# A change to a kernel

A Trainium2 kernel in Tile. Each change is traced through the code before it is run; then its result is given, and at the end why.

## The inputs

From the reference program:

~~~python
D_MODEL = 1024
BATCH = 1
SEQ = 512
DEPTH = 1
GRID_W = 64
CTX_LEN = 256
NA_HEAD_DIM = 64
N_NA_HEADS = (D_MODEL // 2) // NA_HEAD_DIM
NA_WIDTH = N_NA_HEADS * NA_HEAD_DIM
NA_WIN_H = 8
NA_WIN_W = 16
NA_QBLOCK_W = 16
NA_KSPAN_W = NA_QBLOCK_W + NA_WIN_W
ROPE_BASE = 10000.0
HG_DK = 128
HG_DV = 128
N_HG_HEADS = (D_MODEL // 2) // HG_DV
HG_KEY_WIDTH = N_HG_HEADS * HG_DK
HG_WIDTH = N_HG_HEADS * HG_DV
HG_CHUNK = 32
MIX_WIDTH = NA_WIDTH + HG_WIDTH
IN_COLS = 3 * NA_WIDTH + 3 * HG_KEY_WIDTH + 2 * HG_WIDTH
N_EXPERTS = 16
EC_CAPACITY_FACTOR = 2
D_EXPERT = ((8 * D_MODEL // 3 + 63) // 64) * 64
RMS_EPS = 1e-6
kernel_name = 'hybrid_na_hgrn2_ec_diffusion_block'
_drawn_inputs = setup_inputs
def setup_inputs(seed: int = 0) -> dict:
    key = jax.random.key(seed)
    ks = jax.random.split(key, 19)
    nrm = jax.random.normal
    d = D_MODEL
    f32 = jnp.float32
    return {
        'x': nrm(ks[0], (BATCH, SEQ, d), f32),
        'c': nrm(ks[1], (BATCH, d), f32),
        'ctx': nrm(ks[2], (BATCH, CTX_LEN, d), f32),
        'c_ctx': nrm(ks[3], (d,), f32),
        'w_mod': 0.5 * d ** -0.5 * nrm(ks[4], (DEPTH, d, 6 * d), f32),
        'b_mod': 0.01 * nrm(ks[5], (DEPTH, 6 * d), f32),
        'g_pre1': 1.0 + 0.05 * nrm(ks[6], (DEPTH, d), f32),
        'g_post1': 1.0 + 0.05 * nrm(ks[7], (DEPTH, d), f32),
        'g_pre2': 1.0 + 0.05 * nrm(ks[8], (DEPTH, d), f32),
        'g_post2': 1.0 + 0.05 * nrm(ks[9], (DEPTH, d), f32),
        'w_in': d ** -0.5 * nrm(ks[10], (DEPTH, d, IN_COLS), f32),
        'w_out': MIX_WIDTH ** -0.5 * nrm(ks[11], (DEPTH, MIX_WIDTH, d), f32),
        'na_rpb': 0.1 * nrm(ks[12], (DEPTH, N_NA_HEADS, 2 * NA_WIN_H - 1, 2 * NA_WIN_W - 1), f32),
        'hg_lb_logits': 0.5 * nrm(ks[13], (DEPTH + 1, HG_KEY_WIDTH), f32),
        'hg_norm': 1.0 + 0.05 * nrm(ks[14], (DEPTH, HG_DV), f32),
        'w_router': d ** -0.5 * nrm(ks[15], (DEPTH, d, N_EXPERTS), f32),
        'w_gate': d ** -0.5 * nrm(ks[16], (DEPTH, N_EXPERTS, d, D_EXPERT), f32),
        'w_up': d ** -0.5 * nrm(ks[17], (DEPTH, N_EXPERTS, d, D_EXPERT), f32),
        'w_down': D_EXPERT ** -0.5 * nrm(ks[18], (DEPTH, N_EXPERTS, D_EXPERT, d), f32),
    }
def setup_inputs(seed=0):
    import zlib
    import numpy as np
    out = dict(_drawn_inputs(seed))
    spreads = {}
    factors = {'g_post2': 3.807, 'na_rpb': 3.149}
    for name, (base, spread) in spreads.items():
        noise = np.random.default_rng([zlib.crc32(name.encode()), seed]).standard_normal(out[name].shape)
        drawn = base * np.exp(spread * noise) if base else spread * noise
        out[name] = jnp.asarray(drawn.astype(out[name].dtype))
    for name, factor in factors.items():
        out[name] = (out[name] * factor).astype(out[name].dtype)
    return out
~~~

## The kernel

This version passes the check below. Parts that the changes do not touch are left out, as marked.

~~~python
from contextlib import ExitStack
import numpy as np
import concourse.bass as bass
import concourse.tile as tile
from concourse import mybir
from concourse._compat import with_exitstack
F32 = mybir.dt.float32
F32R = mybir.dt.float32r
BF16 = mybir.dt.bfloat16
U32 = mybir.dt.uint32
I32 = mybir.dt.int32
AF = mybir.ActivationFunctionType
OP = mybir.AluOpType
PSUM = bass.MemoryType.PSUM
D = 1024
KT = D // 128
SEQ = 512
CTX = 256
NT = SEQ + CTX
# ... lines 20 to 23 left out
NE = 16
CAP = 64
# ... lines 26 to 28 left out
COLS = {"qn": 0, "kn": 512, "vn": 1024, "qh": 1536, "zf": 2048, "zb": 2560, "ih": 3072, "gh": 3584}
C_ID = 0
C_IOTA = 128
C_WIN = C_IOTA + 64
C_RC = C_WIN + 96
# ... lines 34 to 53 left out
    for v, (j, c0) in enumerate(((0, 0), (1, 8), (3, 32))):
# ... lines 55 to 61 left out
    same = s // CH == k // CH
# ... lines 63 to 78 left out
    return np.stack(m, axis=1).astype(np.float32)
# ... lines 80 to 83 left out
def moe_block(ctx: ExitStack, tc: tile.TileContext, I, out, dbg=None):
    nc = tc.nc
    dbg = dbg or {}
    V, S, G, T = nc.vector, nc.scalar, nc.gpsimd, nc.tensor
    def pool(name, bufs=1, side=None, space=None):
# ... lines 89 to 100 left out
    def big(shape, name, dt=F32):
        return heap.tile(list(shape), dt, name=name, tag="h8", bufs=NSLOT)
# ... lines 103 to 105 left out
    def mmt(shape=(128, 512)):
        return pst(shape, "mm", 2)
    def aux(shape=(128, 512)):
        return pst(shape, "aux", 4)
    def otl(shape=(128, 512)):
        return pst(shape, "o", 2)
    side, side2 = [], []
    def tick(n=1, of=side):
        for _ in range(n):
            while of:
                try:
                    next(of[0])
                    break
                except StopIteration:
                    of.pop(0)
    def slot(n=3):
        tick(n)
        tick(1, side2)
    def drain():
        while side2:
            tick(1, side2)
        while side:
            tick()
    cst_cm, cst = pool("cst", side="left")
    cc = cst.tile([128, C_RC], F32, name="cc")
# ... lines 131 to 133 left out
    ident = cc[:, C_ID:C_ID + 128]
# ... lines 135 to 152 left out
    def rnorm_of(ss0, ss1, rs):
        V.tensor_scalar(rs, ss0, ss1, D * EPS, op0=OP.add, op1=OP.add)
        G.tensor_tensor(rs, rs, pm05[:, 0:1], op=OP.pow)
    def rstd_of(ss, rs, n, of=D):
# ... lines 157 to 175 left out
    raws, wparts = {}, {}
    def load(u):
        if u < len(ulist):
            name, half = ulist[u]
            c0 = COLS[name] + 256 * half
            raws[u] = big((128, KT, 256), "wraw")
            nc.sync.dma_start(raws[u], I["w_in"][c0 // 256])
    def split(u, k0=0, k1=KT):
        if u < len(ulist):
            if k0 == 0:
                wparts[u] = big((128, KT, 256), "whi", F32R), big((128, KT, 256), "wlo", F32R)
            hi, lo = (w[:, k0:k1] for w in wparts[u])
            raw = raws[u][:, k0:k1]
# ... lines 189 to 202 left out
    junk = ep.tile([128, D], F32, name="junk")
    def mean_x(i):
        S.activation(junk, xt[i], AF.Square, accum_out=ss[:, i:i + 1])
# ... lines 206 to 225 left out
    xT = ep.tile([128, KT, NT], F32, name="xT")
# ... lines 227 to 287 left out
    def modulated(s, ks, t0, t1):
        for k in ks:
            x = xT[:, k, t0:t1]
            hi, lo = hT(0, k, t0, t1), hT(1, k, t0, t1)
# ... lines 292 to 383 left out
    def mod_rest(rows):
        for b in range(2):
            part = big((128, 2048), "part")
# ... lines 387 to 418 left out
    at = []
# ... lines 420 to 432 left out
    def hgrn_head(h, fks, q, v):
        X = {}
        for d in range(2):
            X[d] = {}
        for d in range(2):
# ... lines 438 to 445 left out
            V.tensor_tensor_scan(out=bc, data0=one_r, data1=bc, initial=0.0, op0=OP.mult, op1=OP.add)
        yield
        for d in range(2):
            x, bb = X[d], X[d]["bb"]
            x["ee"] = ee = t2k("ee")
            S.activation(ee, bb[:, 0:512], AF.Exp)
            x["kd"] = kd = gp.tile([128, NT], F32, name="kd", bufs=2)
            S.activation(kd[:, 0:512], bb[:, 0:512], AF.Exp, scale=-1.0)
            last = 512 if d else 767
            S.activation(kd[:, 512:768], bb[:, 512:768], AF.Exp, scale=-1.0, bias=bb[:, last:last + 1])
        yield
        for d in range(2):
            x, fk = X[d], fks[d]
            ee, kd = x["ee"], x["kd"]
            x["qx"] = qx = gp.tile([128, 4, 224], F32, name="qx", bufs=2)
# ... lines 461 to 464 left out
            e = gp.tile([128, 4, 4], F32, name="e", bufs=2)
            pre = gp.tile([128, 4, 4], F32, name="pre", bufs=2)
            suf = gp.tile([128, 4, 4], F32, name="suf", bufs=2)
            x["dt"] = dt_ = gp.tile([128, 4], F32, name="dt", bufs=2)
# ... lines 469 to 471 left out
            G.tensor_mul(chunks(ke), chunks(kd[:, 0:512]),
                         e.rearrange("p t i -> p (t i)")[:, :, None].to_broadcast([128, 16, CH]))
            q0v = q0.rearrange("p t (i c) -> p t i c", c=CH)
            i2 = sorted([o[2], o[3]])
            for n, i in enumerate(i2):
                pi = i + 1 if d else i - 1
                G.tensor_mul(qx[:, :, o2 + CH * n:o2 + CH * n + CH], q0v[:, :, i, :],
                             e[:, :, pi, None].to_broadcast([128, 4, CH]))
            n3 = i2.index(o[3])
            G.tensor_mul(qx[:, :, o3:o3 + CH], qx[:, :, o2 + CH * n3:o2 + CH * n3 + CH],
                         e[:, :, o[1], None].to_broadcast([128, 4, CH]))
# ... lines 483 to 487 left out
            G.tensor_mul(chunks(kt), chunks(ke),
                         suf.rearrange("p t i -> p (t i)")[:, :, None].to_broadcast([128, 16, CH]))
# ... lines 490 to 495 left out
            for t in range(4):
                G.tensor_mul(chunks(qt)[:, 4 * t:4 * t + 4], q0v[:, t],
                             pre[:, t, :, None].to_broadcast([128, 4, CH]))
            yield
        order = [[0, 1, 2, 3], [3, 2, 1, 0]]
        for d in range(2):
            x = X[d]
            pA = aux((128, 4, 128))
            for t in range(4):
                T.matmul(pA[:, t], x["kd"][:, t * 128:(t + 1) * 128], x["q0"][:, t], start=True, stop=True)
            V.copy_predicated(at[d], maskf[d][:, None, :].to_broadcast([128, 4, 128]), pA)
            yield
        for d in range(2):
            x = X[d]
            x0 = 0 if d else 32
            groups = ((0, 0, 32), (32, 0, 64), (96, 0, 96)) if d else ((0, 32, 96), (96, 64, 64), (160, 96, 32))
            for t2 in range(2):
                pX = aux((128, 2, 192))
                for i in range(2):
                    t = 2 * t2 + i
                    T.matmul(pX[:, i], x["ke"][:, t * 128:(t + 1) * 128], x["qx"][:, t, x0:x0 + 192],
                             start=True, stop=True)
                for src, dst, n in groups:
                    V.copy_predicated(at[d][:, 2 * t2:2 * t2 + 2, dst:dst + n],
                                      maskx[d][:, None, src:src + n].to_broadcast([128, 2, n]),
                                      pX[:, :, src:src + n])
                yield
        for d in range(2):
            x = X[d]
            pT = aux((128, 3, 128))
            for n, t in enumerate(order[d][:3]):
                T.transpose(pT[:, n], x["kt"][:, t * 128:(t + 1) * 128], ident)
            pT2 = aux((128, 2, 128))
            for t in range(2):
                T.transpose(pT2[:, t], x["kd"][:, 512 + 128 * t:640 + 128 * t], ident)
            x["kT"] = kT = gp.tile([128, 5, 128], F32, name="kT", bufs=1)
            S.activation(kT[:, 0:3], pT, AF.Copy)
            S.activation(kT[:, 3:5], pT2, AF.Copy)
            yield
            pS = aux((128, 4, 128))
            T.matmul(pS[:, 3], kT[:, 3], v[:, 4], start=True, stop=False)
            T.matmul(pS[:, 3], kT[:, 4], v[:, 5], start=False, stop=True)
            for n, t in enumerate(order[d][:3]):
                T.matmul(pS[:, n], kT[:, n], v[:, t], start=True, stop=True)
            x["st"] = st = t2k("st", (128, 4, 128))
            V.tensor_copy(st[:, order[d][0]], pS[:, 3])
            for n in range(3):
                a, b = order[d][n], order[d][n + 1]
                V.scalar_tensor_tensor(st[:, b], st[:, a], x["dt"][:, a:a + 1], pS[:, n], op0=OP.mult, op1=OP.add)
# ... lines 545 to 547 left out
        po = otl((128, 4, 128))
        for t in range(4):
            T.matmul(po[:, t], both[:, t], v[:, t], start=(t == 0), stop=False, skip_group_check=True)
            for d in range(2):
                x = X[d]
                T.matmul(po[:, t], x["qt"][:, t * 128:(t + 1) * 128], x["st"][:, t], start=False, stop=(d == 1),
# ... lines 554 to 556 left out
        so = gp.tile([128, 4], F32, name="so", bufs=2)
        ro = gp.tile([128, 4], F32, name="ro", bufs=2)
        for t in range(4):
            S.activation(y[:, t], po[:, t], AF.Square, accum_out=so[:, t:t + 1])
        rstd_of(so, ro, 4, 128)
        for t in range(4):
            V.scalar_tensor_tensor(y[:, t], po[:, t], ro[:, t:t + 1], gate[:, t, h], op0=OP.mult, op1=OP.mult)
# ... lines 564 to 566 left out
        pY = aux((128, 512))
        for t in range(4):
            T.transpose(pY[:, t * 128:(t + 1) * 128], y[:, t], ident)
# ... lines 570 to 572 left out
    def hgrn_pair(pr, fk, qs, vs):
        S.preload_act_table_set("natural_log_exp_and_others")
        for f in range(2):
            yield from hgrn_head(2 * pr + f, [fk[0][f], fk[1][f]], qs[f], vs[:, :, f * 128:(f + 1) * 128])
    for pr in range(2):
# ... lines 578 to 580 left out
        for f in range(2):
            q = gp.tile([128, 4, 128], F32, name="q", bufs=4)
            p = feat(w, f, 0, 512)
            S.activation(q, p.rearrange("p (t c) -> p t c", t=4), AF.Copy)
            qs.append(q)
# ... lines 586 to 589 left out
        for t2 in range(3):
            p = mmt((128, 2, 256))
# ... lines 592 to 596 left out
        for d in range(2):
            w = begin(u)
            u += 1
            for f in range(2):
                k_ = gp.tile([128, NT], F32, name="fk", bufs=4)
                for t0, t1 in ((0, 512), (512, 768)):
                    p = feat(w, f, t0, t1)
                    S.activation(k_[:, t0:t1], p, AF.Sigmoid)
                    if t0:
                        tick(1)
# ... lines 607 to 609 left out
                V.tensor_scalar(k_, k_, omlb[:, h:h + 1], lb[:, h:h + 1], op0=OP.mult, op1=OP.add)
                fk[d].append(k_)
        side.append(hgrn_pair(pr, fk, qs, vs))
# ... lines 613 to 619 left out
        V.stream_shuffle(t2, src, mask=swap)
# ... lines 621 to 624 left out
    kvc = big((128, 2, 4, 256), "kvc")
    kctx = kvc[:, 0]
    vc = kvc[:, 1].rearrange("p a b -> p (a b)").rearrange("p (t f) -> p t f", t=2)
    for half in range(2):
        w = begin(u)
        u += 1
        for f in range(2):
            hp = 2 * half + f
            p = feat(w, f, 0, 512)
            t1, t2 = rope(p, t2k)
            G.tensor_add(krot[:, hp], t1, t2)
            slot()
            p = feat(w, f, 512, 768)
            S.activation(kctx[:, hp], p, AF.Copy)
            tick(1)
    vd = dram([8, 8, 8, 512], F32, name="vd")
    vnat = big((128, 4, 512), "vnat")
    for half in range(2):
        w = begin(u)
        u += 1
        for t2 in range(3):
            p = mmt((128, 2, 256))
            for i in range(2):
                toks(w, (2 * t2 + i) * 128, p[:, i])
            c = slice(256 * half, 256 * half + 256)
            if t2 < 2:
                V.tensor_copy(vnat[:, 2 * t2:2 * t2 + 2, c], p)
            else:
                S.activation(vc[:, :, c], p, AF.Copy)
            slot()
    for t in range(4):
        for i in range(2):
            nc.sync.dma_start(vd[:, 2 * t + i], vnat[64 * i:64 * i + 64, t])
    vnat = None
    drain()
    gate = None
    close(g_cm)
    k_cm, keep = pool("keep", side="right")
    bef = keep.tile([128, 7, 128], BF16, name="bef")
    nc.gpsimd.dma_start(bef, I["bef"])
    before = [bef[:, 3 - j:7 - j].rearrange("p b c -> p (b c)") for j in range(4)]
    n_cm, np_ = pool("na", side="right")
    ve = big((128, 4, 512), "ve")
    vo = big((128, 3, 512), "vo")
# ... lines 669 to 684 stand in the diff
            for wx, lx in ((0, 0), (1, 0), (0, 1)):
                for k in range(2):
                    T.matmul(p, lhs[lx][:, 2 * k2 + k], w[k2][wx][:, k, n * 512:(n + 1) * 512],
                             start=(m == 0), stop=(m == 11))
                    m += 1
    qb = [big((128, 4, 2, 2, 128), f"qb{i}") for i in range(2)]
    def n2k(name):
# ... lines 692 to 729 stand in the diff
    def att_b(s):
        pT = aux((128, 4, 128))
        for i in range(4):
            T.transpose(pT[:, i], s[:, i * 128:(i + 1) * 128], ident)
        sT = np_.tile([128, 4, 128], F32, name="sT", bufs=4)
        S.activation(sT, pT, AF.Copy)
        return sT
    def att_c(j, hp, sT):
        if hp == 0:
            pos[j] = otl((128, 4, 128))
        for i in range(4):
            vv = vt[j][i] if i < 2 else vc[:, i - 2]
# ... lines 742 to 763 stand in the diff
    att = attention()
    for half in range(2):
        w = begin(u)
        u += 1
        for f in range(2):
            hp = 2 * half + f
            p = feat(w, f, 0, 512)
            qs_ = n2k("qsc")
            S.activation(qs_, p, AF.Copy, scale=-0.125)
            t1, t2 = rope(qs_, n2k)
            a1, a2, a3 = (a.rearrange("p (r j q) -> p r j q", r=8, j=4) for a in (t1, t2, qs_))
            for j in range(4):
                dst = qb[j // 2][:, hp, 0, j % 2].rearrange("p (r q) -> p r q", q=16)
                G.tensor_add(dst, a1[:, :, j], a2[:, :, j])
            for i in range(2):
                dst = qb[i][:, hp, 1].rearrange("p j (r q) -> p r j q", q=16)
                S.activation(dst, a3[:, :, 2 * i:2 * i + 2], AF.Copy)
            if half:
                next(att)
            else:
                for h in (2 * f, 2 * f + 1):
                    S.activation(mhi[:, h], mixh[:, h], AF.Copy)
                    V.tensor_sub(mlo[:, h], mixh[:, h], mhi[:, h].bitcast(F32))
        if half == 0:
            mixh = None
# ... lines 789 to 794 stand in the diff
        for j in range(4):
            for n in range(2):
                p = mmt()
# ... lines 798 to 804 stand in the diff
    wo_na = []
    gx = big((128, 2, D), "gx")
    g1, xr1 = gx[:, 0], gx[:, 1]
    def modrow(v):
        return modd.rearrange("b (v h) c -> (b v) (h c)", v=2)[v:v + 1]
    def gain(t, v):
        nc.sync.dma_start(t, modrow(v).to_broadcast([128, D]))
    gain(g1, 0)
    ssT = keep.tile([128, 2, KT], F32, name="ssT")
    sh2T, s2T = ssT[:, 0], ssT[:, 1]
# ... lines 815 to 833 stand in the diff
        for n in range(2):
            c = slice(n * 512, (n + 1) * 512)
            if hp == 0:
# ... lines 837 to 854 stand in the diff
        S.activation(a, a, AF.Exp, bias=sm[:, 1:2], accum_out=sm[:, 2:3])
        if between:
            between()
        V.reciprocal(sm[:, 3:4], sm[:, 2:3])
# ... lines 859 to 871 stand in the diff
        junk = junk3[:, 0:512]
        for n, c in enumerate(halves):
            p = mmt()
            outproj(p, (nhi, nlo), wo_na, n)
            V.tensor_add(x1[:, c], p, x1[:, c])
            S.activation(junk, x1[:, c], AF.Square, accum_out=sj[:, n:n + 1])
            yield
        for c in halves:
            V.tensor_mul(x1[:, c], x1[:, c], g1[:, c])
        rnorm_of(sj[:, 0:1], sj[:, 1:2], sj[:, 2:3])
        yield
# ... lines 883 to 894 stand in the diff
    s3 = keep.tile([128, 16], F32, name="s3")
    ax3 = np_.tile([128, NE], F32, name="ax3")
    def before_last():
        nc.gpsimd.dma_start(xr3, I["xb"][384:512, :])
        yield
        for n, c in enumerate(halves):
            S.activation(junk3[:, 0:512], xr3[:, c], AF.Square, accum_out=s3[:, 14 + n:15 + n])
        V.tensor_scalar(s3[:, 13:14], s3[:, 14:15], s3[:, 15:16], D * EPS, op0=OP.add, op1=OP.add)
        for pr_ in router(xr3):
            if pr_ is None:
# ... lines 905 to 929 stand in the diff
        G.tensor_tensor(q(7), q(7), pm05[:, 0:1], op=OP.pow)
        a = affs[:, 3]
        V.scalar_tensor_tensor(a, pr_, q(2), ax3, op0=OP.mult, op1=OP.add)
        def rows_of(n):
            c = halves[n]
            V.scalar_tensor_tensor(x1[:, c], x1[:, c], q(2), xr3[:, c], op0=OP.mult, op1=OP.add)
        rows_of(0)
        V.scalar_tensor_tensor(a, a, q(7), cr, op0=OP.mult, op1=OP.add)
# ... lines 938 to 943 stand in the diff
        n = c1 - c0
        full = keep.tile([128, 512], BF16, name="cmp", bufs=1)
        for i, j in enumerate(rows):
            a = affs[:, j, e:e + 1]
            q = 256 * (i % 2) if n == 128 else 0
            junk = full[:, q:q + n]
            V.tensor_scalar(junk, row[:, c0:c1], a, 0.0, op0=OP.is_gt, op1=OP.add,
                            accum_out=rk[:, j, part:part + 1])
            junk = full[:, q + 128:q + 256] if n == 128 else junk
            V.scalar_tensor_tensor(junk, row[:, c0:c1], a, before[j][:, c0:c1], op0=OP.is_equal, op1=OP.mult,
                                   accum_out=rk[:, j, part + 1:part + 2])
    def spread(e, row, j0, j1):
# ... lines 956 to 985 stand in the diff
    gx = g1 = xr1 = x3 = xr3 = junk3 = None
    m_cm, mp = pool("moe", side="right")
    acc = []
    iota = cc[:, C_IOTA:C_IOTA + CAP]
    def one_hot(hot, rk, i, j0=0, j1=4):
        n = j1 - j0
        rt = mp.tile([128, 4], F32, name="rt", bufs=2)
        V.tensor_reduce(rt[:, 0:n], rk[:, j0:j1], axis=mybir.AxisListType.X, op=OP.add)
        V.tensor_tensor(hot[:, j0:j1, i], iota[:, None, :].to_broadcast([128, n, CAP]),
                        rt[:, 0:n, None].to_broadcast([128, n, CAP]), op=OP.is_equal)
        V.tensor_tensor(hot[:, 4 + j0:4 + j1, i], hot[:, j0:j1, i],
                        rsx[:, j0:j1, None].to_broadcast([128, n, CAP]), op=OP.mult)
    def select(e0, out):
        room = big((128, 2048), "room")
        hot = room[:, 0:1024].rearrange("p (j i c) -> p j i c", j=8, i=2)
        xT = room[:, 1024:2048].rearrange("p (k i c) -> p k i c", k=KT, i=2)
        back = mp.tile([128, 512], F32R, name="back", tag="back", bufs=2)
        gt = mp.tile([128, 2], F32, name="gt", bufs=2)
        out.append((xT, back, gt))
        def normed(k, dst, src, on_s=True):
            if on_s:
                S.activation(dst, src, AF.Identity, scale=s2T[:, k:k + 1], bias=sh2T[:, k:k + 1])
            else:
                V.tensor_scalar(dst, src, s2T[:, k:k + 1], sh2T[:, k:k + 1], op0=OP.mult, op1=OP.add)
        def gather():
            for k4 in range(2):
                pX = aux((128, 4, 2, CAP))
                for k in range(4):
                    for j in range(4):
                        T.matmul(pX[:, k], res[j][:, (4 * k4 + k) * 128:(4 * k4 + k + 1) * 128], hot[:, 4 + j],
                                 start=(j == 0), stop=(j == 3))
# ... lines 1017 to 1040 stand in the diff
                row = aux()
                rk = mp.tile([128, 4, 2], F32, name="rk", bufs=2)
                spread(e, row, 0, 4)
                ranks(e, row, rk, range(4), 0, 512, 0)
                one_hot(hot, rk, i)
            yield
# ... lines 1047 to 1053 stand in the diff
        pg = aux((128, 2))
        for j in range(4):
            T.matmul(pg, hot[:, j], affs[:, j, e0:e0 + 2], start=(j == 0), stop=(j == 3))
        V.tensor_copy(gt, pg)
        pT = aux()
        for j in range(4):
            T.transpose(pT[:, j * 128:(j + 1) * 128], hot[:, j].rearrange("p i c -> p (i c)"), ident)
        S.activation(back, pT, AF.Copy)
        if e0 + 2 == NE:
            hot2 = big((128, 4, 2, CAP), "hot2")
            for i in range(2):
                G.tensor_copy(hot2[:, :, i], hot[:, 0:4, 1])
            back2 = big((128, 512), "back2", F32R)
            gt2 = mp.tile([128, 1], F32, name="gt2")
            out.append((xT, back2, gt2))
            yield
            pg = aux((128, 1))
            for j in range(4):
                T.matmul(pg, hot2[:, j], affs[:, j, NE - 1:NE], start=(j == 0), stop=(j == 3))
            V.tensor_copy(gt2, pg)
            pT = aux()
            for j in range(4):
                T.transpose(pT[:, j * 128:(j + 1) * 128], hot2[:, j].rearrange("p i c -> p (i c)"), ident)
            S.activation(back2, pT, AF.Copy)
    cuts = [(c, min(512, DE - c)) for c in range(0, DE, 512)]
    def expert(e, xT, y, i):
        xe = [xT[:, k, i] for k in range(KT)]
        hid = mp.tile([128, 22, CAP], F32, name="hidT", bufs=1)
        def turn(c, n, sl):
            f0 = c // 128
            pT = aux((128, 4, CAP))
            nf = n // 128
            for f in range(nf):
                T.transpose(pT[:, f], sl[:, f * 128:f * 128 + 128], ident[0:64, 0:64])
            V.tensor_copy(hid[:, f0:f0 + nf], pT[:, 0:nf])
        late = None
        for ci, (c, n) in enumerate(cuts):
            ws = [], []
            for k4, m_ in ((0, 0), (0, 1), (1, 0), (1, 1)):
                nm, t = ("w_gate", "w_up")[m_], ws[m_]
                if n < 256:
                    if k4 == 0:
                        w = big((128, KT, n), nm) if e else keep.tile([128, KT, n], F32, name="wk", bufs=2)
                        nc.sync.dma_start(w, I["w_gu2"][e, m_])
                        t += [w[:, 0:4], w[:, 4:8]]
                else:
                    if c == 0 and nm == "w_gate" and e != 1:
                        w = keep.tile([128, 4, 512], F32, name="wk", bufs=2)
                    elif (c, nm, k4) in ((1536, "w_up", 0), (1536, "w_up", 1), (2048, "w_gate", 0)):
                        w = mp.tile([128, 4, 512], F32, name="wx", bufs=3)
                    else:
                        w = big((128, 4, 512), nm)
                    nc.sync.dma_start(w, I["w_gu"][e, ci, m_, k4])
                    t.append(w)
            p = mmt()
            for k in range(KT):
                for g in range(2):
                    T.matmul(p[64 * g:64 * g + 64, 0:n], xe[k], ws[g][k // 4][:, k % 4, 0:n],
                             start=(k == 0), stop=(k == KT - 1))
            if late:
                turn(*late)
            sl = mp.tile([64, 512], F32, name="sl", bufs=1)
# ... lines 1116 to 1120 left out
            tick(3 if e == NE - 1 else 1)
        if e == NE - 1:
            yield from down_last(hid, late, turn)
            return
        pd = otl()
        for f0 in range(0, 22, 2):
            w = big((128, 2, D), "w_down")
            if f0 < 20:
                nc.sync.dma_start(w, I["w_dn"][e, f0 // 2])
            else:
                w = w.rearrange("p k c -> p (k c)")[:, 0:1536]
                nc.sync.dma_start(w, I["w_dn2"][e])
            for f in range(2):
                for g in range(2):
                    if f0 + f == 21:
                        r, ww = slice(64 * g, 64 * g + 64), w[:, 1024:1536]
                    else:
                        r, ww = slice(0, 128), (w[:, f] if f0 < 20 else w)[:, g * 512:(g + 1) * 512]
# ... lines 1139 to 1142 left out
            if f0 % 4 == 2:
                tick()
        yield
        for g in range(2):
            S.activation(y[i * CAP:(i + 1) * CAP, g * 512:(g + 1) * 512], pd[64 * g:64 * g + 64], AF.Copy)
    pieces = [(0, 512), (512, 256), (768, 256)]
    def down_last(hid, late, turn):
        for q, (c0, nc_) in enumerate(pieces):
            pd = otl()
            step = 2048 // nc_
            for f0 in range(0, 20, step):
# ... lines 1154 to 1156 left out
                nc.sync.dma_start(w[:, 0:m + end * nc_ * 3 // 2], I[f"w_dl{q}"][:, f0 * nc_:f1 * nc_ + end * nc_ * 3 // 2])
                ends_ = w[:, m:]
                if f1 == 20 and not end:
                    ends_ = big((128, 2048), "w_down")
                    nc.sync.dma_start(ends_[:, 0:nc_ * 3 // 2], I[f"w_dl{q}"][:, 20 * nc_:20 * nc_ + nc_ * 3 // 2])
                for f in range(f0, f1 if f1 < 20 else 22):
                    g = f % 2
                    if f == 21:
                        for g in range(2):
                            r, h = slice(64 * g, 64 * g + 64), nc_ // 2
# ... lines 1167 to 1170 left out
                if q == 0 and f0 == 4:
                    turn(*late)
                    drain()
                    side.append(preload())
                tick(1 + (q > 0))
            yield pd[:, 0:nc_]
    def parts(dst, src, gate_):
        S.activation(dst[0], src, AF.Copy, scale=gate_)
        V.scalar_tensor_tensor(dst[1], src, gate_, dst[0].bitcast(F32), op0=OP.mult, op1=OP.subtract)
    def add_rows(j, n, back, yn):
        p = mmt()
        for i in range(2):
            T.matmul(p, back[:, j * 128:(j + 1) * 128], yn[i], start=(i == 0), stop=(i == 1))
        return acc[j][:, n * 512:(n + 1) * 512], p
    def scatter(e0, back, gt, y, r=slice(0, 2 * CAP)):
        if not acc:
            acc2 = [big((128, 2, D), f"acc{i}") for i in range(2)]
            acc.extend(acc2[j // 2][:, j % 2] for j in range(4))
        yy = big((128, 2, 2, 512), "yy", F32R)
        for n in range(2):
            for i in range(2):
                q = slice(i * CAP, (i + 1) * CAP)
# ... lines 1193 to 1195 left out
        for j in range(4):
            for n in range(2):
                a, p = add_rows(j, n, back[r], [yy[r, 0, n], yy[r, 1, n]])
# ... lines 1199 to 1205 left out
    for _ in range(2):
        next(s0)
    side.append(s0)
    for e0 in range(0, NE, 2):
        xT, back, gt = sel.pop(0)
        y = mp.tile([128, D], F32, name="y", bufs=1)
        for _ in expert(e0, xT, y, 0):
            pass
        drain()
        if e0 + 2 < NE:
            side.append(select(e0 + 2, sel))
            for _ in expert(e0 + 1, xT, y, 1):
                pass
            drain()
            side.append(scatter(e0, back, gt, y))
    side.append(scatter(NE - 2, back, gt, y, slice(0, CAP)))
    xT2, back2, gt2 = sel.pop(0)
    g2 = big((128, 2, D), "g2")[:, 0]
    gain(g2, 3)
    sums = mp.tile([128, 4, 4], F32, name="sums")
# ... lines 1226 to 1229 left out
    def preload():
        for j in range(4):
            ends.append(aux((128, 256)))
            T.matmul(ends[j], ident, acc[j][:, 768:1024], start=True, stop=False)
            yield
    def totals(q, c):
        for j in range(4):
            p = mmt((128, c.stop - c.start))
# ... lines 1238 to 1241 left out
            S.activation(o[j][:, c], a, AF.Square, accum_out=sums[:, j, q:q + 1])
            G.tensor_mul(a, a, g2[:, c])
            if q:
                V.tensor_scalar(sums[:, j, 3:4], sums[:, j, 0:1], sums[:, j, 1:2], D * EPS, op0=OP.add, op1=OP.add)
            yield
    for q, pd in enumerate(expert(NE - 1, xT, None, 1)):
        if q:
            drain()
        c = slice(pieces[q][0], sum(pieces[q]))
        parts([yl[:, 0, c], yl[:, 1, c]], pd, gt2)
        if q < 2:
            side.append(totals(q, c))
# ... lines 1254 to 1256 left out
    rsl = mp.tile([128, 4], F32, name="rsl")
    for j in range(4):
        S.activation(o[j][:, c], ends[j], AF.Square, accum_out=sums[:, j, 2:3])
# ... lines 1260 to 1263 left out
    a, b, c = slice(0, 512), slice(512, 768), slice(768, 1024)
    for j in range(4):
        r = rsl[:, j:j + 1]
        rows = slice(j * 128, (j + 1) * 128)
        S.activation(o[j][:, b], acc[j][:, b], AF.Copy, scale=r)
        G.tensor_add(o[j][:, b], o[j][:, b], res[j][:, b])
        V.scalar_tensor_tensor(o[j][:, c], ends[j], r, g2[:, c], op0=OP.mult, op1=OP.mult)
        V.scalar_tensor_tensor(o[j][:, a], acc[j][:, a], r, res[j][:, a], op0=OP.mult, op1=OP.add)
        (V if j > 1 else G).tensor_add(o[j][:, c], o[j][:, c], res[j][:, c])
# ... lines 1273 to 1278 left out
def layout(x, c, ctx, c_ctx, w_mod, b_mod, g_pre1, g_post1, g_pre2, g_post2, w_in, w_out, na_rpb,
           hg_lb_logits, hg_norm, w_router, w_gate, w_up, w_down):
    x, ctx = np.asarray(x), np.asarray(ctx)
# ... lines 1282 to 1305 left out
    for q, (c0, n) in enumerate(((0, 512), (512, 256), (768, 256))):
# ... lines 1307 to 1337 left out
~~~

## The check

Each version is built for the chip and then run in the instruction-level simulator with its race detector on. The run must end, and the outputs must be finite and agree with the reference within bounds. A version can fail by a data race, a semaphore race, a deadlock, NaN or inf, wrong values, a read of memory that it has not written, or a refusal by the build. The simulator fills memory that was never written with NaN and refuses most reads of bytes that still belong to an earlier tile. Tile gives a tile its slot at its first write; tiles of one tag take their slots in the order in which the code first writes them, while other ready work may be reordered; a deadlock over slots is found when the kernel is built.

## Change 1, to the kernel above

~~~diff
--- before.py
+++ after.py
@@ -669,16 +669,24 @@
     vblk = vd.rearrange("b r c f -> (b r c) f")
     nc.sync.dma_start(ve, vblk.rearrange("(m p) f -> p m f", p=128))
     nc.sync.dma_start(vo, vblk[64:448].rearrange("(m p) f -> p m f", p=128))
-    def wout(k2):
+    def wout_load(k2):
         raw = big((128, 2, D), "woraw")
         nc.sync.dma_start(raw, I["w_out"][k2])
+        return raw
+    def wout_split(raw, to):
         hi = big((128, 2, D), "wohi", F32R)
         lo = big((128, 2, D), "wolo", F32R)
+        to.append((hi, lo))
         for i in range(8):
             k, c = i // 4, slice(256 * (i % 4), 256 * (i % 4) + 256)
             S.activation(hi[:, k, c], raw[:, k, c], AF.Copy)
             V.tensor_sub(lo[:, k, c], raw[:, k, c], hi[:, k, c].bitcast(F32))
-        return hi, lo
+            yield
+    def wout(k2):
+        to = []
+        for _ in wout_split(wout_load(k2), to):
+            pass
+        return to[0]
     def outproj(p, lhs, w, n):
         m = 0
         for k2 in range(2):
@@ -692,38 +700,45 @@
         return np_.tile([128, 512], F32, name=name, tag="s", bufs=6)
     rpb = np_.tile([128, 8, 272], F32, name="rpb")
     nc.sync.dma_start(rpb, I["rpb"])
-    wr = np_.tile([128, KT, NE], F32, name="wr")
-    nc.sync.dma_start(wr, I["w_router"].rearrange("(k p) e -> p k e", p=128))
+    wr = np_.tile([128, KT, 32], F32, name="wr")
+    G.memset(wr, 0.0)
+    nc.sync.dma_start(wr[:, :, 0:NE], I["w_router"].rearrange("(k p) e -> p k e", p=128))
+    sel4 = np_.tile([128, NE], F32, name="sel4")
+    V.tensor_reduce(sel4, ident.rearrange("p (g c) -> p c g", g=4)[:, 0:NE], axis=mybir.AxisListType.X, op=OP.add)
     biases = [np_.tile([128, 512], F32, name=f"bias{i}") for i in range(2)]
     for b in biases:
         G.memset(b[:, 256:512], 0.0)
     vt = [[ve[:, 0], ve[:, 1]], [vo[:, 0], vo[:, 1]], [vo[:, 1], vo[:, 2]], [ve[:, 2], ve[:, 3]]]
     pos = {}
-    def att_a(j, hp):
-        c0 = (0, 8, 24, 32)[j]
+    def att_bias(j, hp):
         off = (16, 8, 8, 0)[j]
         var = (0, 1, 1, 2)[j]
         win = cc[:, C_WIN + 32 * var:C_WIN + 32 * var + 32]
-        pa = [slice(64 * g, 64 * g + 64) for g in range(2)]
         for g in range(2):
             G.tensor_sub(biases[g][:, 0:256].rearrange("p (b r c) -> p r b c", b=4, r=8),
                          win[:, None, :].to_broadcast([128, 8, 32]).rearrange("p r (b c) -> p r b c", c=8),
                          rpb[:, 2 * hp + g, off:off + 256].rearrange("p (r b c) -> p r b c", r=8, b=4))
+    def att_s(j, hp):
+        c0 = (0, 8, 24, 32)[j]
+        pa = [slice(64 * g, 64 * g + 64) for g in range(2)]
         p = [aux(), aux()]
         kw = krot[:, hp].rearrange("p (r b c) -> p b r c", r=8, b=8)[:, c0 // 8:c0 // 8 + 4]
         for g in range(2):
             T.matmul(p[g][:, 0:256], qb[j // 2][pa[g], hp, 0, j % 2], kw[pa[g]], start=True, stop=True)
         for g in range(2):
             T.matmul(p[g][:, 256:512], qb[j // 2][pa[g], hp, 1, j % 2], kctx[pa[g], hp], start=True, stop=True)
+        return p
+    def att_m(p):
         r = []
         for g in range(2):
             s = n2k("s")
             mn = np_.tile([128, 4], F32, name="mn", bufs=8)
             V.tensor_tensor_reduce(out=s, in0=p[g], in1=biases[g], op0=OP.add, op1=OP.min, scale=1.0, scalar=3e38,
                                    accum_out=mn[:, 1:2])
-            S.activation(s, s, AF.Exp, scale=-1.0, bias=mn[:, 1:2], accum_out=mn[:, 2:3])
             r.append((s, mn))
         return r
+    def att_e(s, mn):
+        S.activation(s, s, AF.Exp, scale=-1.0, bias=mn[:, 1:2], accum_out=mn[:, 2:3])
     def att_n(s, mn):
         V.reciprocal(mn[:, 3:4], mn[:, 2:3])
         V.tensor_scalar(s, s, mn[:, 3:4], None, op0=OP.mult)
@@ -742,22 +757,26 @@
             for g in range(2):
                 T.matmul(pos[j][64 * g:64 * g + 64, hp], vv[:, hp * 128 + g * 64:hp * 128 + g * 64 + 64], sT[g][:, i],
                          start=(i == 0), stop=(i == 3))
+    units = [(j, hp) for j in range(4) for hp in range(4)]
     def attention():
-        units = [(j, hp) for j in range(4) for hp in range(4)]
         A, B = {}, {}
         for n in range(len(units) + 3):
             if n < len(units):
-                A[n] = att_a(*units[n])
+                att_bias(*units[n])
+                p = att_s(*units[n])
+            if n >= 3:
+                att_c(*units[n - 3], B.pop(n - 3))
             if 0 <= n - 1 < len(units):
                 for a in A[n - 1]:
                     att_n(*a)
+            if n < len(units):
+                A[n] = att_m(p)
             if 0 <= n - 2 < len(units):
                 B[n - 2] = [att_b(a[0]) for a in A.pop(n - 2)]
-            if n >= 3:
-                j, hp = units[n - 3]
-                att_c(j, hp, B.pop(n - 3))
-                done(j, hp)
-            yield
+            if n < len(units):
+                for a in A[n]:
+                    att_e(*a)
+            yield n
     mhi = big((128, HG, 4, 128), "mhi", F32R)
     mlo = big((128, HG, 4, 128), "mlo", F32R)
     wo = []
@@ -789,6 +808,7 @@
             wo.append(wout(2))
     tab = rc = rsn = None
     wo.append(wout(3))
+    ctx.enter_context(tc.manual_schedule())
     res2 = [big((128, 2, D), f"res{i}") for i in range(2)]
     res = [res2[j // 2][:, j % 2] for j in range(4)]
     def out_state(mhi, mlo, wo):
@@ -798,7 +818,7 @@
                 outproj(p, (mhi[:, :, j], mlo[:, :, j]), wo, n)
                 S.activation(res[j][:, n * 512:(n + 1) * 512], p, AF.Copy)
                 yield
-    side.append(out_state(mhi, mlo, wo))
+    state_part = out_state(mhi, mlo, wo)
     mhi = mlo = wo = None
     affs = keep.tile([128, 4, NE], F32, name="affs")
     rsx = keep.tile([128, 4], F32, name="rsx")
@@ -815,19 +835,33 @@
     for i in range(2):
         nc.sync.dma_start(ssT[:, i], modrow(1 + i)[0].rearrange("(k p) -> p k", p=128))
     cr = keep.tile([128, NE], F32, name="cr")
+    def products(x):
+        pl = aux((128, 128))
+        for k in range(KT):
+            g = 32 * (k % 4)
+            T.matmul(pl[g:g + 32], wr[:, k], x(k), start=(k < 4), stop=(k >= 4), tile_position=(0, g))
+        lg = np_.tile([128, 128], F32, name="lg", bufs=1)
+        V.tensor_copy(lg, pl)
+        yield
+        pr_ = aux((128, NE))
+        T.matmul(pr_, lg, sel4, start=True, stop=True)
+        yield pr_
     def shift_logits():
-        pr_ = aux((128, NE))
-        for k in range(KT):
-            T.matmul(pr_, sh2T[:, k:k + 1].to_broadcast([128, 128]), wr[:, k], start=(k == 0), stop=(k == KT - 1))
+        for pr_ in products(lambda k: sh2T[:, k:k + 1].to_broadcast([128, 128])):
+            if pr_ is None:
+                yield
         V.tensor_copy(cr, pr_)
-        V.tensor_tensor(wr, wr, s2T[:, :, None].to_broadcast([128, KT, NE]), op=OP.mult)
+        V.tensor_tensor(wr[:, :, 0:NE], wr[:, :, 0:NE], s2T[:, :, None].to_broadcast([128, KT, NE]), op=OP.mult)
         yield
     x3 = big((128, 2, D), "x3")
     xr3, junk3 = x3[:, 0], x3[:, 1]
     early = {}
+    def parts_of_heads():
+        nhl = big((128, 2, 4, 128), "nhl", F32R)
+        return nhl[:, 0], nhl[:, 1]
     def project(j, hp):
         if hp == 0:
-            early[j] = ([np_.tile([128, 4, 128], F32R, name=nm, bufs=1) for nm in ("nhi", "nlo")], [mmt(), mmt()])
+            early[j] = (parts_of_heads(), [mmt(), mmt()])
         (nhi, nlo), p = early[j]
         S.activation(nhi[:, hp], pos[j][:, hp], AF.Copy)
         V.tensor_sub(nlo[:, hp], pos[j][:, hp], nhi[:, hp].bitcast(F32))
@@ -837,18 +871,15 @@
                 T.matmul(p[n], ident, res[j][:, c], start=True, stop=False)
             for m, (wx, a) in enumerate(((0, nhi), (1, nhi), (0, nlo))):
                 T.matmul(p[n], a[:, hp], wo_na[hp // 2][wx][:, hp % 2, c], start=False, stop=(hp == 3 and m == 2))
-    def router(x, evac=S):
+    def router(x):
         hT2 = np_.tile([128, KT, 128], F32, name="hT2", bufs=1)
         for k4 in range(2):
             pT = aux((128, 4, 128))
             for i in range(4):
                 T.transpose(pT[:, i], x[:, (4 * k4 + i) * 128:(4 * k4 + i + 1) * 128], ident)
             S.activation(hT2[:, 4 * k4:4 * k4 + 4], pT, AF.Copy)
-            yield
-        pr_ = aux((128, NE))
-        for k in range(KT):
-            T.matmul(pr_, hT2[:, k], wr[:, k], start=(k == 0), stop=(k == KT - 1))
-        yield pr_
+        yield
+        yield from products(lambda k: hT2[:, k])
     def soft(j, sm, between=None):
         a = affs[:, j]
         V.tensor_reduce(sm[:, 1:2], a, axis=mybir.AxisListType.X, op=OP.max, negate=True)
@@ -859,13 +890,10 @@
         V.tensor_scalar(a, a, sm[:, 3:4], None, op0=OP.mult)
     halves = [slice(n * 512, (n + 1) * 512) for n in range(2)]
     def finish(j):
-        nhi = np_.tile([128, 4, 128], F32R, name="nhi", bufs=1)
-        nlo = np_.tile([128, 4, 128], F32R, name="nlo", bufs=1)
+        nhi, nlo = parts_of_heads()
         S.activation(nhi, pos[j], AF.Copy)
         V.tensor_sub(nlo, pos[j], nhi.bitcast(F32))
         nc.gpsimd.dma_start(xr1, I["xb"][j * 128:(j + 1) * 128, :])
-        if not wo_na:
-            wo_na.extend([wout(0), wout(1)])
         yield
         x1 = res[j]
         sj = np_.tile([128, 8], F32, name="sj", bufs=2)
@@ -883,12 +911,11 @@
         for n, c in enumerate(halves):
             V.scalar_tensor_tensor(x1[:, c], x1[:, c], sj[:, 2:3], xr1[:, c], op0=OP.mult, op1=OP.add)
             S.activation(junk, x1[:, c], AF.Square, accum_out=sj[:, 3 + n:4 + n])
-            if n:
-                rnorm_of(sj[:, 3:4], sj[:, 4:5], rsx[:, j:j + 1])
-            yield
+        yield
         for pr_ in router(x1):
             if pr_ is None:
                 yield
+        rnorm_of(sj[:, 3:4], sj[:, 4:5], rsx[:, j:j + 1])
         V.scalar_tensor_tensor(affs[:, j], pr_, rsx[:, j:j + 1], cr, op0=OP.mult, op1=OP.add)
         soft(j, np_.tile([128, 4], F32, name="sm", bufs=2))
         yield
@@ -905,25 +932,30 @@
                 yield
         V.tensor_copy(ax3, pr_)
         yield
-    def finish_last():
+    def warm(n):
+        p = otl((128, 256))
+        for i in range(n):
+            T.matmul(p, ident, cc[:, 0:256], start=True, stop=True)
+    def finish_last(between):
         p = early[3][1]
         x1 = res[3]
         junk, junkv = (junk3[:, c] for c in halves)
         q = lambda n: s3[:, n:n + 1]
+        warm(2)
         for n, c in enumerate(halves):
             S.activation(junk, p[n], AF.Square, accum_out=q(n))
             V.tensor_mul(x1[:, c], p[n], g1[:, c])
-        products = router(x1)
-        next(products)
-        next(products)
-        c = halves[0]
-        V.scalar_tensor_tensor(junkv, x1[:, c], 2.0, xr3[:, c], op0=OP.mult, op1=OP.mult, accum_out=q(3))
-        S.activation(junk, x1[:, c], AF.Square, accum_out=q(5))
-        rnorm_of(q(0), q(1), q(2))
-        c = halves[1]
-        V.scalar_tensor_tensor(junkv, x1[:, c], 2.0, xr3[:, c], op0=OP.mult, op1=OP.mult, accum_out=q(4))
-        V.scalar_tensor_tensor(junkv, x1[:, c], 1.0, x1[:, c], op0=OP.mult, op1=OP.mult, accum_out=q(6))
-        pr_ = next(products)
+        logits = router(x1)
+        next(logits)
+        warm(2)
+        for n, c in enumerate(halves):
+            V.scalar_tensor_tensor(junkv, x1[:, c], 2.0, xr3[:, c], op0=OP.mult, op1=OP.mult, accum_out=q(3 + n))
+            S.activation(junk, x1[:, c], AF.Square, accum_out=q(5 + n))
+            if n == 0:
+                rnorm_of(q(0), q(1), q(2))
+        between()
+        next(logits)
+        pr_ = next(logits)
         V.tensor_scalar(q(7), q(5), q(6), q(2), op0=OP.add, op1=OP.mult)
         V.tensor_scalar(q(7), q(7), q(3), q(4), op0=OP.add, op1=OP.add)
         V.tensor_scalar(q(7), q(7), q(2), q(13), op0=OP.mult, op1=OP.add)
@@ -938,6 +970,7 @@
         soft(3, np_.tile([128, 4], F32, name="sm", bufs=2), lambda: rows_of(1))
         for n, c in enumerate(halves):
             S.activation(junk, x1[:, c], AF.Square, accum_out=q(8 + n))
+        warm(8)
     def last_factor():
         rnorm_of(s3[:, 8:9], s3[:, 9:10], rsx[:, 3:4])
     def ranks(e, row, rk, rows, c0, c1, part):
@@ -956,30 +989,45 @@
         for j in range(j0, j1):
             T.transpose(row[:, j * 128:(j + 1) * 128], affs[:, j, e:e + 1].to_broadcast([128, 128]), ident)
     first = {}
-    def ranks_first(part):
-        if part == 0:
-            first["row"] = otl()
-            first["rk"] = keep.tile([128, 4, 4], F32, name="rk4")
-            spread(0, first["row"], 0, 3)
-        else:
-            ranks(0, first["row"], first["rk"], range(3), 0, 384, 0)
-        yield
-    def done(j, hp):
-        if j == 3 and hp > 1:
-            for i in range(0 if hp == 2 else hp, hp + 1):
-                project(j, i)
-        if hp == 3 and j < 3:
-            side.append(finish(j))
-            if j == 1:
-                side.append(before_last())
-            if j == 2:
-                side.extend([ranks_first(0), ranks_first(1)])
-    side.append(shift_logits())
-    for n, _ in enumerate(att):
-        tick(2 if n < 6 else 3)
-    ctx.enter_context(tc.manual_schedule())
-    drain()
-    finish_last()
+    def ranks_first():
+        first["row"] = row = otl()
+        first["rk"] = rk = keep.tile([128, 4, 6], F32, name="rk4")
+        G.memset(rk, 0.0)
+        spread(0, row, 0, 2)
+        ranks(0, row, rk, range(2), 0, 256, 0)
+        yield
+        spread(0, row, 2, 3)
+        ranks(0, row, rk, range(2), 256, 384, 2)
+        yield
+        ranks(0, row, rk, [2], 0, 384, 0)
+        yield
+    def na_weights():
+        raws = [wout_load(k2) for k2 in range(2)]
+        yield
+        for raw in raws:
+            for n, _ in enumerate(wout_split(raw, wo_na)):
+                if n % 4 == 3:
+                    yield
+    na_w, shift, last3, rank1 = na_weights(), shift_logits(), before_last(), ranks_first()
+    fin = [finish(j) for j in range(3)]
+    st = state_part
+    plan = {
+        2: [st, st, na_w], 3: [st, st], 4: [st, shift], 5: [st, shift], 6: [st], 7: [st, na_w],
+        8: [na_w, na_w, fin[0]], 9: [na_w, fin[0]], 10: [fin[0], fin[0]], 11: [fin[0], fin[1], last3],
+        12: [fin[0], fin[1]], 13: [fin[0], fin[1], fin[1]], 14: [fin[0], fin[1], last3, fin[2]],
+        15: [fin[2], fin[2], fin[1]], 16: [fin[2], fin[1], last3, 0], 17: [fin[2], fin[1], last3, 1],
+        18: [fin[2], fin[2], rank1, 2],
+    }
+    for n in att:
+        for a in plan[n]:
+            if isinstance(a, int):
+                project(3, a)
+            else:
+                next(a, None)
+    project(3, 3)
+    next(fin[2], None)
+    next(rank1)
+    finish_last(lambda: next(rank1))
     if "aff" in dbg:
         nc.gpsimd.dma_start(dbg["aff"].rearrange("(t p) e -> p t e", p=128), affs)
     close(n_cm)
@@ -1017,24 +1065,31 @@
                 for k in range(4):
                     normed(4 * k4 + k, xT[:, 4 * k4 + k], pX[:, k])
                 yield
-        def gather_one(i):
-            for k2 in range(4):
-                pX = aux((128, 2, CAP))
-                for k in range(2):
-                    for j in range(4):
-                        T.matmul(pX[:, k], res[j][:, (2 * k2 + k) * 128:(2 * k2 + k + 1) * 128], hot[:, 4 + j, i],
-                                 start=(j == 0), stop=(j == 3))
-                for k in range(2):
-                    normed(2 * k2 + k, xT[:, 2 * k2 + k, i], pX[:, k], k == 0)
+        def gather_one(i, pG, js):
+            for j in js:
+                for g in range(2):
+                    T.matmul(pG[64 * g:64 * g + 64], hot[:, 4 + j, i], res[j][:, g * 512:(g + 1) * 512],
+                             start=(j == 0), stop=(j == 3))
+            if js[-1] < 3:
+                return
+            xg = mp.tile([128, 512], F32, name="xg", tag="back", bufs=2)
+            S.activation(xg, pG, AF.Copy)
+            pX = aux((128, 4, 2, CAP))
+            for k in range(4):
+                T.transpose(pX[:, k].rearrange("p g c -> p (g c)"), xg[:, k * 128:(k + 1) * 128], ident)
+            for k in range(KT):
+                normed(k, xT[:, k, i], pX[:, k % 4, k // 4], k % 2 == 0)
         for i in range(2):
             e = e0 + i
             if e == 0:
                 row, rk = first["row"], first["rk"]
                 spread(e, row, 3, 4)
                 ranks(e, row, rk, [3], 0, 384, 0)
-                ranks(e, row, rk, range(3), 384, 512, 2)
+                ranks(e, row, rk, range(3), 384, 512, 4)
                 one_hot(hot, rk, i, 0, 3)
-                ranks(e, row, rk, [3], 384, 512, 2)
+                pG = aux()
+                gather_one(i, pG, [0, 1, 2])
+                ranks(e, row, rk, [3], 384, 512, 4)
                 last_factor()
                 one_hot(hot, rk, i, 3, 4)
             else:
@@ -1047,7 +1102,10 @@
             if e0 == 0:
                 for _ in range(2 * i):
                     yield
-                gather_one(i)
+                if i:
+                    gather_one(i, aux(), [0, 1, 2, 3])
+                else:
+                    gather_one(i, pG, [3])
                 yield
         if e0:
             yield from gather()
~~~

### Trace

**Step 1. Hunks.**
- `wout` splits into `wout_load` and the generator `wout_split`; heap tiles `woraw`, `wohi`, `wolo`.
- `wr` widens to `[128, KT, 32]`, memset by G, then a DMA fills 16 columns. `sel4` is new. `att_a` becomes `att_bias`, `att_s`, `att_m`, `att_e`.
- `attention` is reordered and yields `n`; `done` is gone.
- `manual_schedule` is entered before the attention loop. `state_part` replaces a `side` entry.
- `products`: `pl` (aux), `lg` (`np_`, `bufs=1`), `pr_` (aux). `nhi`/`nlo` move to heap tile `nhl`.
- `router` ends in `products`; `hT2` keeps `bufs=1`. `finish` has fewer yields and a later `rnorm_of`.
- `warm` writes `otl` tiles; `finish_last(between)`.
- `ranks_first` has three steps, with `rk4` as `[128, 4, 6]`; a `plan` table drives all generators.
- `gather_one` accumulates in `pG`, copies to `xg` (tag `back`), transposes. The e==0 ranks use part 4.

**Step 2. Does `products` compute the logits?** For k=0..7, g is 0,32,64,96,0,32,64,96. `pl[g:g+32]` gets `wr[:, k].T @ x(k)`, with `start` for k<4 and `stop` for k>=4. The open groups lie in different quadrants, and the Trainium skill's PSUM page says `first_mm` clears bits per bank and per written quadrant, so k=1 does not disturb k=0's bits. Partition 32g+c of `lg` holds expert c. `sel4[p, e]` sums `ident[p, 32g+e]` over g, so it is 1 exactly where p mod 32 = e<16. `lg.T @ sel4` is the wanted `[128, 16]`. Columns 16..31 of `wr` are zero from `G.memset(wr, 0.0)`. The values are right.

**Step 3. Does `wo_na` exist before its use?** `for n in att` begins at n=2, because `next(att)` ran twice in the half-1 loop. `na_w` runs at 2 (loads), 7, 8, 8, 9: four half-splits after the loads. `fin[0]` first calls `outproj` at its second step, in `9: [na_w, fin[0]]`, after the last half-split. `st` takes 2+2+1+1+1+1 = 8 steps, ending at 7 just before the first split. This is closed by the plan row for 9. `NSLOT` is left out, so the heap total cannot be formed.

**Step 4. `finish` step by step.** From its yields: s1 heads; s2 and s3 `outproj` halves; s4 gain and norm; s5 residual; s6 `router` transposes and the `hT2` writes; s7 `pl` and `lg`; s8 `pr_`, `affs`, `soft`.
- `fin[0]`: 8, 9, 10, 10, 11, 12, 13, 14.
- `fin[1]`: 11, 12, 13, 13, 14, 15, 16, 17.
- `fin[2]`: 14, 15, 15, 16, 17, 18, 18, then the `next` after the loop.

`before_last` has four steps: the DMA; the squares, transposes and `hT2` writes; `pl` and `lg`; `pr_` and `ax3`. `last3` stands in rows 11, 14, 16, 17.

**Step 5. Does `project(3, 0)` starve the `mm` tag?** It takes both `mm` slots at n=16 until `finish_last`. The last other `mmt()` before that is `fin[2]` s3 at n=15. It does not starve it.

**Step 6. Tag "o".** `pos[2]` at n=11 needs `pos[0]` free (s1 at 8). `pos[3]` at n=15 needs `pos[1]` free (s1 at 11). `row` at n=18 needs `pos[2]` free (s1 at 14). The `warm` tiles follow `project(3, 3)`, the last reader of `pos[3]`, and can reuse that slot from the free pool while `row` lives on.

**Step 7. Can the single `hT2` slot serve the order in `plan`?** `hT2 = np_.tile([128, KT, 128], F32, name="hT2", bufs=1)` is one tag with one slot. The writes and reads in trace order are:
- n=12 `fin[0]` s6 writes, n=13 s7 reads: released.
- n=14, row `[fin[0], fin[1], last3, fin[2]]`: `last3` step 2 writes its tile, call it A, through `S.activation(hT2[...], pT, AF.Copy)`. Its reader is the `pl` matmul of `last3` step 3.
- n=15, row `[fin[2], fin[2], fin[1]]`: `fin[1]` s6 writes tile B of the same tag. A is still unread.
- n=16, row `[fin[2], fin[1], last3, 0]`: `fin[1]` s7 reads B in `T.matmul(pl[g:g+32], wr[:, k], x(k), ...)`; only then does `last3` step 3 read A.

B's first write on ScalarE needs A's release. A's release needs the `pl` matmuls of `last3`. On TensorE those stand behind the `pl` matmuls of `fin[1]`, which need B written. The cycle is S copy of B → T `pl` of `last3` → T `pl` of `fin[1]` → S copy of B. The Trainium skill says matmuls start and complete in program order, so the engine cannot jump the queue.

**Step 8. Could reordering break the cycle?** `ctx.enter_context(tc.manual_schedule())` now stands before these steps; how far it fixes the order is not printed. Suppose ready work may still move. Both `pl` tiles are of tag `aux`, and tiles of one tag are first written in code order, so the `pl` of `fin[1]` must be first written before the `pl` of `last3`. The former needs B, B needs A released, and A needs the latter. The cycle stands either way, and no count of free `aux` slots changes it.

**Step 9. Is `lg` alike?** `lg` has `bufs=1`. At n=16 `fin[1]` s7 writes it and `last3` step 3 writes the next one, while the first is read by `fin[1]` s8 only at n=17. In trace order VectorE stops at the second `lg` copy. `project(3, 0)` then lacks its `V.tensor_sub(nlo...)`, its matmuls block TensorE, and the `pr_` matmul of `fin[1]` is never reached. This is a second slot cycle in trace order.

**Step 10. Remaining places.** The rank parts are 0..256, 256..384 and 384..512 for j=0,1, and 0..384 and 384..512 for j=2,3; unused columns of `rk4` come from `G.memset(rk, 0.0)`, so the reduction over six columns is sound. `gather_one` gives partitions 64g+c; after transposition `pX[:, k % 4, k // 4]` is feature block k, matching `res[j][:, g * 512:...]`. `rnorm_of` now follows `products`, but `sj[:, 3:5]` was written at s5. None of these fails before step 7.

**Step 11. Weighing.** The arithmetic looks sound throughout. The fault met first is the `hT2` interleaving of `last3` and `fin[1]` in plan rows 14 to 16, holding in trace order and under permitted reordering; the `lg` overlap in rows 16 and 17 adds a second cycle. Forecast: the build should report a deadlock over tile slots.

Verdict before the run: it deadlocks (chance of passing: 6 in 100).

### Result

The version deadlocked.

~~~text
DeadlockException: Deadlock detected!
Tile hT2_4180 (needed by I-4186, InstActivation from kernel.py::880) is waiting for a slot of tag 'hT2' (without tag= or offset=, a tile's tag is its name) of pool 'na' (bufs=1); all of that tag's slots are held by hT2_4089.
If the tiles on a line above must be live at the same time, raise bufs= for their tag or give some of them another tag.
  line 1389, in kernel: with tile.TileContext(nc) as tc:
~~~

## Trying a fix

Step 7: `hT2_4180`, needed by `I-4186`, is tile B of `fin[1]`; `hT2_4089` is tile A of `last3`, holding the only slot (`bufs=1`). `last3` must read A before B is written and, for step 9, read its `lg` before `fin[1]` writes the next.

~~~diff
--- before.py
+++ after.py
@@ -1016,5 +1016,5 @@
         8: [na_w, na_w, fin[0]], 9: [na_w, fin[0]], 10: [fin[0], fin[0]], 11: [fin[0], fin[1], last3],
         12: [fin[0], fin[1]], 13: [fin[0], fin[1], fin[1]], 14: [fin[0], fin[1], last3, fin[2]],
-        15: [fin[2], fin[2], fin[1]], 16: [fin[2], fin[1], last3, 0], 17: [fin[2], fin[1], last3, 1],
+        15: [fin[2], fin[2], last3, fin[1]], 16: [fin[2], last3, fin[1], 0], 17: [fin[2], fin[1], 1],
         18: [fin[2], fin[2], rank1, 2],
     }
~~~

Row 15 makes `last3` read its `hT2` before `fin[1]` writes one. Its `lg` follows the read of row 14 and is read in row 16 before `fin[1]` writes the next; `fin[2]` comes after both. No tile or byte is added, and `last3` still takes four steps. The remaining risk is that the later code, with `pG`, `warm` and the packed `products`, was never reached by the failed build. Chance of passing: 85 in 100.

The patched version passed the check.

The run confirms that the new rows build and pass; the patched version was not run on a chip. The risk named before the run was too wide for the packed `products`: in code order `shift_logits` runs it in rows 4 and 5 and `fin[0]` in rows 13 and 14, before the write that found no slot. The patch cures the fault: all of the change's hunks stay, and only steps 3 and 4 of `last3` move, each one row earlier, so step 3 has less other work between it and step 2. It does not test the `lg` overlap alone. Two slots each for `hT2` and `lg` is another place, but would cost space and was not run.

## Why change 1 failed

The rule is that a tile's slot is free for the next tile of its tag only after the earlier tile's last access, here a read, so with `bufs=1` the next tile's first write waits for that access, and the order deadlocks where that access in turn waits, through its engine's queue, its inputs or the order of a tag, for the next tile's write. The check text gives the slot at first write. Before the change, `tick` stepped only `of[0]` until it ended, so one generator in `side` finished its router before the next began.

On a chip. The build stops while the instructions are being ordered, so no program exists and nothing reaches a chip.

The trace in hindsight. Step 7 decided it by listing the writes and reads of `hT2` row by row, and step 8 shows that free reordering would not help, since tag `aux` keeps code order. Step 9's second cycle over `lg` follows from the printed order, but no run shows it alone. The patched version does not have it: the `lg` copy of `last3` stands in row 15 after the `fin[0]` read of row 14, its reader in row 16 before the `fin[1]` copy. Step 3 left the heap total open because `NSLOT` is left out; the pass settles that it fits. The pass also bears out steps 2, 5, 6 and 10 for the simulator.

To carry over. When generators stepped from a hand-written plan share a tag with `bufs=1`, list for each tile its writing row and its last reading row across all generators. Where another generator writes that tag between the two, check that the earlier tile's reader does not wait, directly or through other work, for that write; keeping such writes out of the interval is the simple safe order.
